# A change to a kernel

A Trainium2 kernel in raw Bass. Each change is traced through the code before it is run; then its result is given, and at the end why.

## The inputs

From the reference program:

~~~python
D_MODEL = 1024
BATCH = 1
SEQ = 512
DEPTH = 4
CTX_LEN = 256
GRID_W = 64
N_MIXERS = 3
EPS = 1e-6
GDN_HEAD_DIM = 128
GDN_QK_HEADS = D_MODEL // GDN_HEAD_DIM
GDN_V_HEADS = 2 * GDN_QK_HEADS
GDN_KEY_DIM = GDN_QK_HEADS * GDN_HEAD_DIM
GDN_VAL_DIM = GDN_V_HEADS * GDN_HEAD_DIM
GDN_CONV_DIM = 2 * GDN_KEY_DIM + GDN_VAL_DIM
GDN_IN_DIM = GDN_CONV_DIM + GDN_VAL_DIM + 4 * GDN_V_HEADS
GDN_CONV_WIDTH = 4
GDN_CHUNK = 64
LRU_WIDTH = D_MODEL
LRU_BLOCKS = 8
LRU_BLOCK = LRU_WIDTH // LRU_BLOCKS
LRU_CONV_WIDTH = 4
LRU_C = 8.0
ATT_HEAD_DIM = 64
ATT_Q_HEADS = D_MODEL // ATT_HEAD_DIM
ATT_KV_HEADS = ATT_Q_HEADS // 4
ATT_GROUP = ATT_Q_HEADS // ATT_KV_HEADS
ATT_Q_DIM = ATT_Q_HEADS * ATT_HEAD_DIM
ATT_KV_DIM = ATT_KV_HEADS * ATT_HEAD_DIM
ATT_IN_DIM = 2 * ATT_Q_DIM + 2 * ATT_KV_DIM
ATT_WINDOW = 128
ATT_BLOCK = 128
ROPE_BASE = 10000.0
N_GDN_LAYERS = (DEPTH + 2) // 3
N_LRU_LAYERS = (DEPTH + 1) // 3
N_ATT_LAYERS = DEPTH // 3
~~~

The reference program's inputs, by name, type and shape:

~~~text
x: float32 [1, 512, 1024]
c: float32 [1, 1024]
ctx: float32 [1, 256, 1024]
c_ctx: float32 [1024]
ada_w: float32 [4, 1024, 3072]
ada_b: float32 [4, 3072]
norm_pre: float32 [4, 1024]
norm_post: float32 [4, 1024]
gdn_w_in: float32 [2, 1024, 6208]
gdn_conv_w: float32 [2, 4, 4096]
gdn_a_log: float32 [2, 2, 16]
gdn_dt_bias: float32 [2, 2, 16]
gdn_g_norm: float32 [2, 128]
gdn_w_out: float32 [2, 2048, 1024]
lru_w_in: float32 [1, 1024, 2048]
lru_conv_w: float32 [1, 4, 1024]
lru_conv_b: float32 [1, 1024]
lru_w_ra: float32 [1, 2, 8, 128, 128]
lru_b_ra: float32 [1, 2, 1024]
lru_w_ri: float32 [1, 2, 8, 128, 128]
lru_b_ri: float32 [1, 2, 1024]
lru_lam: float32 [1, 2, 1024]
lru_w_out: float32 [1, 1024, 1024]
att_w_in: float32 [1, 1024, 2560]
att_sinks: float32 [1, 16]
att_w_out: float32 [1, 1024, 1024]
~~~

## The kernel

This version passes the check below. Parts that the changes do not touch are left out, as marked.

~~~python
from contextlib import ExitStack
import numpy as np
import concourse.bass as bass
from concourse import mybir
F32 = mybir.dt.float32
U32 = mybir.dt.uint32
BF16 = mybir.dt.bfloat16
ACT = mybir.ActivationFunctionType
ALU = mybir.AluOpType
AX = mybir.AxisListType
ds = bass.ds
D = 1024
# ... lines 13 to 16 left out
NT = T // P
# ... lines 18 to 20 left out
PARTS = ((0, CTX), (CTX, T))
GH = 8
# ... lines 23 to 25 left out
AKV, AGRP, AHD, WIN = 4, 4, 64, 128
# ... lines 27 to 67 left out
        self.sem, self.base = entry
        self.per, self.step, self.n = per, step, 0
        entry[1] += loops * per * step
    def at(self, h, k=None):
        k = self.per if k is None else k
        return h * (self.per * self.step) + (self.base + k * self.step)
# ... lines 74 to 83 left out
def build(nc, a):
    ctx = ExitStack()
    with ctx:
# ... lines 87 to 106 left out
        env.ps = ctx.enter_context(nc.psum_tensor("ps", [P, 8, 512], F32))
# ... lines 108 to 117 left out
        for l in range(LAYERS_RUN):
# ... lines 119 to 121 left out
            elif l % 3 == 1:
# ... lines 123 to 152 left out
def carve(env, specs):
    o, out = 0, {}
    for name, shape, *count in specs:
        n = int(np.prod(shape))
        views = []
        for _ in range(count[0] if count else 1):
# ... lines 159 to 161 left out
            elif len(shape) == 3:
# ... lines 163 to 172 left out
def start_phase(env):
# ... lines 174 to 218 left out
    def scalar(act):
# ... lines 220 to 223 left out
        act.copy(env.stat[:, 0, 0:16], c).then_inc(act_s.sem, 1)
# ... lines 225 to 236 left out
def ada_phase(env):
# ... lines 238 to 272 left out
    def scalar(act):
        with act.Fori(0, DEPTH) as h:
            for c in range(NCH):
                act.wait_ge(used.sem, used.at(h, c + 1))
                act.wait_ge(summed.sem, summed.at(h, c + 1 - 2))
                act.copy(v.part[:, c % 2], env.ps[:, c % 2, :]).then_inc(kept.sem, 1)
# ... lines 279 to 305 left out
def norm_phase(env, l):
# ... lines 307 to 340 left out
    def tensor(pe):
        pe.wait_ge(dv.sem, dv.at(0))
        for k in range(KD):
            for s, (t0, t1) in enumerate(((0, CT), (CT, NT))):
                if k >= 2:
                    pe.wait_ge((ev_c, ev_l)[s].sem, (ev_c, ev_l)[s].at(0, k - 1))
                for t in range(t0, t1):
# ... lines 348 to 351 left out
def project(pe, env, slot, banks):
    for b, (t0, t1) in zip(banks, PARTS):
        for k in range(KD):
            mm = pe.matmul(env.ps[:, b, 0:t1 - t0], env.W[:, slot, k, :], env.hT[:, k, t0:t1],
                           start=(k == 0), stop=(k == KD - 1))
    return mm
def ones_sum(pe, env, src, banks):
    for b, (t0, t1) in zip(banks, PARTS):
        mm = pe.matmul(env.ps[:, b, 0:t1 - t0], env.ones, src[:, t0:t1], start=True, stop=True)
    return mm
PADW = T + 6
PAD_AT = (2, 4 + CTX)
CONVW = T + 2
def conv(dve, acc, pad, w, sig, h):
    dve.tensor_scalar(acc[:, 0:CONVW], pad[:, 0:CONVW], w(0), None, ALU.mult).then_inc(sig.sem, 1)
    dve.wait_ge(sig.sem, sig.next(h))
    for j in range(1, 4):
        dve.scalar_tensor_tensor(acc[:, 0:CONVW], pad[:, j:j + CONVW], w(j), acc[:, 0:CONVW],
                                 ALU.mult, ALU.add).then_inc(sig.sem, 1)
        dve.wait_ge(sig.sem, sig.next(h))
class Seq:
    def __init__(self, env, name, keys, step=1, inner=None):
        if name not in env.counted:
            sem = env.ctx.enter_context(env.nc.semaphore(name))
            env.counted[name] = [sem, step]
            env.raised.append((sem, step))
        entry = env.counted[name]
        self.name, self.keys = name, list(keys)
        self.sem, self.base, self.step, self.n = entry[0], entry[1], step, 0
        self.place = {key: i for i, key in enumerate(self.keys)}
        self.units = {key[0] for key in self.keys} if inner is None else set(inner)
        entry[1] += step * len(self.keys)
    def at(self, *key):
        if key not in self.place:
            assert key[0] not in self.units, (self.name, key)
            return self.base
        return self.base + self.step * (self.place[key] + 1)
    def up(self, *key):
        assert self.keys[self.n] == key, (self.name, self.keys[self.n], key)
# ... lines 391 to 398 stand in the diff
BESIDE_E = {8: (0, 2, 4, 6, 8), 16: (0, 1, 2, 3, 8)}
COST = {"E": (0.5, 0.15, 0.15, 0.15), "0": (1,) * 8, "1": (2,) * 8, "G": (0.52,) * 3, "t": (0.26,) * 3, "k": (0.26,) * 3}
def fill_plan(last):
    plan, done, uses, before, last_in = {}, {}, [], {}, {}
    for n in range(-2, GU + 1):
        unit, tile = 0 <= n + 1 < GU, n < 2 * GH - 2
        fresh = unit and n >= 0
        short = last and n % 2 == 1
        steps, bank = [], 6
        def add(use, b, lo=0, hi=None):
            cost = COST[use[0]] if use[0] in COST else COST[use[1]] if use[0] in "XVZ" else ((1,), (2,))[int(use[1])]
            hi = len(cost) if hi is None else hi
            if lo == 0:
                before[n, use] = (b, last_in.get(b))
                last_in[b] = (n, use)
            first = max(CT, lo) if use == "G0" and short else lo
            steps.extend((use, i, len(cost), cost[i]) for i in range(first, hi))
        order = (["X1"] if short else ["X0", "X1"]) * tile
        wide = ["V0", "V1"] * fresh + ["Z0"] * (fresh and not last)
        order += (["o1"] if last else ["o0", "o1"]) * (0 <= n - 1 < GU)
        if unit:
            beside = order.pop(0) if tile else wide.pop(0)
            parts = BESIDE_E[8 if beside[1] == "0" else 16]
            for i in range(4):
                add(f"E{i}", bank)
                add(beside, 13 - bank, parts[i], parts[i + 1])
        order += wide
        if n == -2:
            order = ["X0", "X1", "V0", "V1"] + ["Z0"] * (not last) + ["Z1", "x0", "x1"]
        for use in order:
            add(use, bank)
            bank = 13 - bank
        normed = (["x1"] if short else ["x0", "x1"]) * (tile and n > -2)
        at = 0
        for use in normed:
            if fresh and last:
                add("Z1", bank, at, at + 3 - len(normed))
                at += 3 - len(normed)
                add(use, 13 - bank)
# ... lines 438 to 440 left out
        small = ["G0", "G1"] * tile + ["k0", "k1"] * (tile and n % 2) + ["t0", "t1"] * unit
        for i, use in enumerate(small):
# ... lines 443 to 449 left out
        evenly = sum(step[3] for step in steps if step[0][0] != "t") - sum(FILL[:2])
        share = max(evenly / sum(FILL[2:]), 0.5) + 0.001
        spent, goal, at = 0.0, 0.0, 0
        for p in range(POS):
            goal += 99 if p == POS - 1 else FILL[p] if p < 2 else FILL[p] * share
# ... lines 455 to 465 left out
def gdn_phase(env, l, j):
# ... lines 467 to 471 left out
    v = carve(env, [("pad", (2, PADW)), ("acc", (2, CONVW)), ("q", (T,)), ("k", (T,)), ("kS", (T,)), ("sq", (T,)),
                    ("vtok", (NT, P)), ("ktok", (NT, P)), ("sz", (2, T)), ("KK", (NT, P)), ("QK", (NT, P)),
                    ("OT", (2, T)), ("S", (2, P)), ("R", (2, P)), ("V", (2, P)), ("VK", (2, P)), ("offneg", (P,)),
                    ("NAT", (NT, P), 2), ("MF", (NT, P), 2), ("MT", (NT, P), 2), ("QKD", (NT, P), 4),
                    ("Xb", (NT, P), 2), ("NATb", (NT, P), 2), ("Mb", (NT, P), 2), ("MTb", (NT, P), 2), ("NLOb", (NT, P), 2), ("nidb", (P,)),
                    ("ELb", (T,)), ("ERb", (T,)), ("capb", (2, P)), ("table", (3 * NT * 2, 16))])
    XLb, NLLb = ([flat(t).bitcast(BF16)[:, i * T:(i + 1) * T].rearrange("p (c n) -> p c n", c=NT) for t in v.MF] for i in range(2))
    NAT, MF, MT, Xb, NATb, Mb, MTb = v.NAT, v.MF, v.MT, v.Xb, v.NATb, v.Mb, v.MTb
    QKD = [[v.QKD[2 * u + d] for d in range(2)] for u in range(2)]
    qdw = env.W[:, 3:6].rearrange("p a b c -> p (a b c)").rearrange("p (i c n) -> p i c n", i=4, c=NT)
    QD = [[qdw[:, 2 * u + d] for d in range(2)] for u in range(2)]
    plan, done, uses, before = fill_plan(last)
    U = range(GU)
    SLOTS = range(-2, GU + 1)
    TILES = range(-2, 2 * GH - 2)
    BOTH = range(2)
    seq = lambda name, keys, step=1: Seq(env, "gdn_" + name, keys, step)
    t_w = seq("t_w", [("w",)], 16)
    t_ld = seq("t_ld", [(k,) for k in ("dt0", "dt1", "al0", "al1")], 16)
    t_set = seq("t_set", [(k,) for k in ("sgn", "neg", "zero", "wpad", "r1", "r0f", "r0b", "pad", "xb0", "xb1", "el", "er", "erm0", "erm1", "off", "nid",
                                         "capf", "capb", "hot0", "hot1")])
    t_pad = seq("t_pad", [("w",)])
    t_mm = seq("t_mm", [(k,) for k in ("rows", "turn", "total")])
    t_dve = seq("t_dve", [(k,) for k in ("z0", "z1", "abs", "pos", "sp", "g", "gcf", "gcb", "lnb", "hi", "r1", "mid", "r2", "low", "tok0", "tok1",
                                         "kd0", "kd1", "kt0", "kt1", "neg")])
    t_act = seq("t_act", [(k,) for k in ("al", "e1", "l1", "eg", "neg0", "neg1", "kdec", "dch0", "dch1")])
    t_row = seq("t_row", [(d, k) for d in BOTH for k in range(7)], 16)
    wx = seq("w_x", [(n,) for n in TILES], 16)
    wv = seq("w_v", [(m,) for m in U], 16)
    wz = seq("w_z", [(m,) for m in U], 16)
    el = seq("el", [(m, i) for m in U for i in range(6)], 16)
    eg = seq("eg", [(m, d) for m in U for d in BOTH], 16)
    st = seq("st", [(m,) for m in U], 16)
    ad = Seq(env, "gdn_fill_done", uses, inner=range(GU - 2))
    aev = Seq(env, "gdn_fill_kept", uses, inner=range(GU - 2))
    natd = seq("nat", [(m, d) for m in U for d in BOTH])
    natb = seq("natb", [(m, d) for m in U for d in BOTH])
    nlo = seq("nlo", [(m, d, k) for m in U for d in BOTH for k in ("rest", "mid", "low")])
    minit = seq("minit", [(m, d, k) for m in U for d in BOTH for k in "mt"])
    inx = seq("inx", [(m, lv, d) for m in U for lv in range(LEVELS) for d in BOTH])
# ... lines 512 to 520 stand in the diff
    convx = seq("convx", [(n, i) for n in TILES for i in range(4)])
    convv = seq("convv", [(m, i) for m in U for i in range(4)])
    sx = seq("silu_x", [(n, i) for n in TILES for i in range(1 if last and n % 2 else 0, 2)])
    sv = seq("silu_v", [(m, i) for m in U for i in range(2)])
    sqx = seq("sqx", [(n,) for n in TILES])
    xrs = seq("x_rs", [(n,) for n in TILES])
    nrm = seq("nrm", [(n,) for n in TILES])
    kkn = seq("kkn", [(h,) for h in range(GH)])
    ksd = seq("ks", [(h,) for h in range(GH)])
    rks = seq("rks", [(m, s, d) for m in U for s in range(1, NT) for d in BOTH])
    rr = seq("rr", [(m, s, d) for m in U for s in range(1, NT) for d in BOTH])
    rv = seq("rv", [(m, s, d) for m in U for s in range(NT) for d in BOTH])
    out_at = lambda s: not last or s >= CT
    rve = seq("rve", [(m, s, d, k) for m in U for s in range(NT) for d in BOTH for k in "kv" if (s < NT - 1 if k == "k" else out_at(s))])
    ro = seq("ro", [(m, s, d) for m in U for s in range(NT) for d in BOTH])
    rue = seq("rue", [(m, s, d, k) for m in U for s in range(NT) for d in BOTH for k in "so" if (s < NT - 1 if k == "s" else out_at(s))])
    osq = seq("osq", [(m,) for m in U])
    ors = seq("o_rs", [(m,) for m in U])
    og = seq("og", [(m, i) for m in U for i in range(2)])
    ZC, KC_, QC, VC = 4096, 1024, 0, 2048
    BW = [1, 0] + list(range(NT - 1, CT - 1, -1))
    def chunk(d, s):
        return s if d == 0 else BW[s]
    first_seen = {}
    for s_ in range(NT):
        for d_ in BOTH:
            first_seen.setdefault(chunk(d_, s_), (s_, d_))
    def half_cols(t, s, par):
        return t.rearrange("p c (b two s) -> p c b two s", two=2, s=s)[:, :, :, par, :]
    def sc_col(kind, c, m, d):
        return v.table[:, (kind * NT + c) * 2 + d, m:m + 1]
    def unit(d, c):
        return env.ps[:, 2 * d + c // 3, (c % 3) * P:(c % 3 + 1) * P]
    def both_banks(d):
        return env.ps[:, 2 * d:2 * d + 2, 0:384]
    def halves(t):
        return t.rearrange("p (i c) n -> p i (c n)", i=2)
    def cols(c):
        return slice(c * P, (c + 1) * P)
# ... lines 560 to 563 left out
    R0, R1, R2, R3, R4, R5 = (flat(t) for t in (MF[0], MF[1], MT[0], MT[1], NAT[0], NAT[1]))
# ... lines 565 to 573 left out
    def sync(sp):
# ... lines 575 to 608 left out
        for n in SLOTS:
# ... lines 610 to 618 left out
            if n + 1 in TILES:
# ... lines 620 to 630 left out
    def tensor(pe):
        ps = env.ps
        pe.wait_ge(t_pad.sem, t_pad.at("w"))
        project(pe, env, 4, (0, 1)).then_inc(*t_mm.up("rows"))
        def table(p):
# ... lines 636 to 646 left out
            if p == POS - 1:
                pe.wait_ge(t_act.sem, t_act.at("dch1"))
                pe.wait_ge(t_dve.sem, t_dve.at("neg"))
        def fill(n, use, i, steps):
            m, part = max(n + 1, 0), int(use[1])
            b, prev = before[n, use]
            t0, t1 = PARTS[part % 2]
# ... lines 654 to 666 left out
            elif use[0] in "XVZ":
# ... lines 668 to 671 left out
                mm = pe.matmul(ps[:, b, 0:t1 - t0], env.W[:, slot, i, :], env.hT[:, i, t0:t1], start=(i == 0), stop=(i == KD - 1))
            elif use[0] in "ox":
# ... lines 674 to 677 left out
                mm = pe.matmul(ps[:, b, 0:t1 - t0], env.ones, v.sq[:, t0:t1], start=True, stop=True)
            else:
# ... lines 680 to 685 left out
                elif use[0] == "k":
# ... lines 687 to 693 left out
        def levels(m, p, sides=BOTH):
            if p == 2:
                for d in BOTH:
                    pe.wait_ge(natb.sem, natb.at(m, d))
                    pe.wait_ge(mtf.sem, mtf.at(m - 1, d))
# ... lines 699 to 702 left out
                    mm = pe.matmul(ps[:, 2 * d + 1, 0:384], env.identb[:],
                                   NATb[d].rearrange("p c (b two) -> p (c b) two", two=2)[:, :, 1 - d], start=True, stop=True)
                    mm.then_inc(*inx.up(m, 0, d))
            elif p < 15 and p % 2:
                lv = (p - 1) // 2
                s = 1 << lv
                for d in BOTH:
                    pe.wait_ge(inm.sem, inm.at(m, lv - 1, d, "t"))
                    mcol = half_cols(Mb[d], s, d)
                    for c in range(NT):
                        mm = pe.matmul(ps[:, 2 * d, c * 64:(c + 1) * 64].rearrange("p (b s) -> p b s", s=s),
                                       NATb[d][:, c], mcol[:, c], start=True, stop=True)
                    mm.then_inc(*inx.up(m, lv, d))
            elif p < 15:
                lv = (p - 2) // 2
                s = 1 << lv
                for d in BOTH:
                    pe.wait_ge(inxe.sem, inxe.at(m, lv, d))
                    xcol = half_cols(Xb[d], s, d)
                    tcol = half_cols(MTb[d], s, 1 - d)
                    for c in range(NT):
                        pe.matmul(ps[:, 2 * d + 1, c * 64:(c + 1) * 64].rearrange("p (b s) -> p b s", s=s),
                                  MTb[d][:, c], xcol[:, c], start=True, stop=True)
                        mm = pe.matmul(ps[:, 2 * d, c * 64:(c + 1) * 64].rearrange("p (b s) -> p b s", s=s),
                                       Xb[d][:, c], tcol[:, c], start=True, stop=True)
                    mm.then_inc(*iny.up(m, lv, d))
            elif p == 15:
                for d in BOTH:
                    pe.wait_ge(inm.sem, inm.at(m, LEVELS - 1, d, "t"))
                    pe.wait_ge(nlo.sem, nlo.at(m, d, "low"))
                    for c in range(NT):
                        for i, part in enumerate((NATb[d][:, c], v.NLOb[d][:, c], NLLb[d][:, c], v.nidb)):
                            pe.matmul(unit(d, c), part, Mb[d][:, c], start=(i == 0), stop=False)
                        mm = pe.matmul(unit(d, c), env.identb[:], env.identb[:], start=False, stop=True)
                    mm.then_inc(*rf.up(m, "r0", d))
            elif p == 16:
                for d in BOTH:
                    pe.wait_ge(xlo.sem, xlo.at(m, d))
                    for c in range(NT):
# ... lines 742 to 753 stand in the diff
                c = chunk(d, s)
                if p % 3 == 0:
                    pe.wait_ge(rue.sem, rue.at(m, s - 1, d, "o" if out_at(s - 1) else "s"))
                    pe.wait_ge(ksd.sem, ksd.at(m // 2))
                    pe.matmul(ps[:, 4 + d, 0:P], v.kS[:, cols(c)], v.S[:, d], start=True, stop=True).then_inc(*rks.up(m, s, d))
                elif p % 3 == 1:
                    if s == 0:
                        pe.wait_ge(mtf.sem, mtf.at(m, d))
                        pe.wait_ge(aev.sem, aev.at(m - 1, "t1"))
                        pe.wait_ge(rue.sem, rue.at(m - 1, NT - 1, d, "o"))
                    else:
                        pe.wait_ge(rr.sem, rr.at(m, s, d))
                    pe.matmul(ps[:, 4 + d, P:2 * P], MT[d][:, c], v.R[:, d] if s else v.vtok[:, c],
                              start=True, stop=True).then_inc(*rv.up(m, s, d))
                else:
                    pe.wait_ge(rve.sem, rve.at(m, s, d, "v" if out_at(s) else "k"))
                    if s < NT - 1:
                        if s == 0:
                            pe.wait_ge(aev.sem, aev.at(m // 2 * 2 - 1, "k1"))
                        mm = pe.matmul(ps[:, 4 + d, 2 * P:3 * P], v.ktok[:, c], v.VK[:, d], start=True, stop=True)
                    if not out_at(s):
                        mm.then_inc(*ro.up(m, s, d))
                        continue
                    pe.wait_ge(qkd.sem, qkd.at(m, d))
                    if s > 0:
                        pe.wait_ge(qdd.sem, qdd.at(m, d))
                        pe.matmul(ps[:, 4 + d, 3 * P:4 * P], v.S[:, d], QD[m % 2][d][:, c], start=True, stop=False)
                    pe.matmul(ps[:, 4 + d, 3 * P:4 * P], v.V[:, d], QKD[m % 2][d][:, c], start=(s == 0),
                              stop=True).then_inc(*ro.up(m, s, d))
        for n in SLOTS:
            for p in range(POS):
                if n == -2:
                    table(p)
                if n + 1 in U and p >= 2:
                    levels(n + 1, p, BOTH if p < POS - 1 else BOTH[:1])
                if n in U and 1 <= p <= 17:
                    scan(n, p)
                for use, i, steps in plan[n, p]:
                    fill(n, use, i, steps)
            if n + 1 in U:
                levels(n + 1, POS - 1, BOTH[1:])
    def scalar(act):
        ps = env.ps
# ... lines 797 to 819 left out
        def keep(n, use):
            m, part = max(n + 1, 0), int(use[1])
            b = before[n, use][0]
            t0, t1 = PARTS[part % 2]
            src = ps[:, b, 0:t1 - t0]
            three = ps[:, b, 0:384].rearrange("p (c n) -> p c n", n=P)
            padded = slice(PAD_AT[part % 2], PAD_AT[part % 2] + t1 - t0)
# ... lines 827 to 831 left out
            elif use[0] == "X":
                act.wait_ge(convx.sem, convx.at(n - 1, 3))
                act.copy(v.pad[:, 0, padded], src).then_inc(*aev.up(n, use))
            elif use[0] == "V":
                act.wait_ge(convv.sem, convv.at(m - 1, 3))
                act.wait_ge(ad.sem, ad.at(n - 1, "t1"))
                act.copy(v.pad[:, 1, padded], src).then_inc(*aev.up(n, use))
            elif use[0] == "Z":
                act.wait_ge(og.sem, og.at(m - 2, 1))
                act.activation(v.sz[:, m % 2, t0:t1], src, ACT.Silu).then_inc(*aev.up(n, use))
            elif use[0] == "G":
                if n % 2 == 0:
                    act.wait_ge(natd.sem, natd.at(n + 1, 1))
                else:
                    act.wait_ge(qkd.sem, qkd.at(n, 1))
                c = CT if part == 0 and q_from(n) else 0
                act.copy((v.KK if n % 2 == 0 else v.QK)[:, 3 * part + c:3 * part + 3], three[:, c:3]).then_inc(*aev.up(n, use))
            elif use[0] == "k":
                act.wait_ge(ro.sem, ro.at(n, NT - 2, 1))
                act.copy(v.ktok[:, 3 * part:3 * part + 3], three).then_inc(*aev.up(n, use))
            elif use[0] == "t":
                act.wait_ge(rr.sem, rr.at(n, NT - 1, 1))
                act.copy(v.vtok[:, 3 * part:3 * part + 3], three).then_inc(*aev.up(n, use))
            else:
                if use[0] == "x" and (part == 0 or q_from(n)):
                    hold(env, act)
                    act.preload_act_table_set(LNEXP)
                sc, e = (1.0 / P, 0) if use[0] == "o" else (1.0, 0) if n % 2 == 0 else (float(P), 1)
                act.activation(v.sq[:, t0:t1], src, ACT.Ln, scale=sc, bias=env.epsc[:, e:e + 1]).then_inc(*aev.up(n, use))
                if part == 1:
                    act.wait_ge(aev.sem, aev.at(n, use))
                    done_sig = ors.up(n - 1) if use[0] == "o" else xrs.up(n)
                    lo = LO if use[0] == "o" else q_from(n)
                    act.activation(v.sq[:, lo:T], v.sq[:, lo:T], ACT.Exp, scale=-0.5).then_inc(*done_sig)
        def levels(m, p):
            for d in BOTH:
                if p == 2:
                    act.wait_ge(natd.sem, natd.at(m, d))
                    act.copy(NATb[d], NAT[d]).then_inc(*natb.up(m, d))
                elif p < 15 and p % 2:
                    lv = (p - 1) // 2
                    s = 1 << lv
                    act.wait_ge(inx.sem, inx.at(m, lv, d))
                    act.copy(half_cols(Xb[d], s, d),
                             ps[:, 2 * d, 0:384].rearrange("p (c b s) -> p c b s", c=NT, s=s)).then_inc(*inxe.up(m, lv, d))
                elif p == 15:
                    act.wait_ge(rf.sem, rf.at(m, "r0", d))
                    act.copy(halves(Xb[d]), both_banks(d)).then_inc(*rev.up(m, 0, d))
# ... lines 880 to 885 stand in the diff
                act.wait_ge(rv.sem, rv.at(m, s, d))
                if s < NT - 1:
                    act.activation(v.VK[:, d], ps[:, 4 + d, P:2 * P], ACT.Copy,
                                   scale=sc_col(KDEC, c, m, d)).then_inc(*rve.up(m, s, d, "k"))
                if out_at(s):
                    act.copy(v.V[:, d], ps[:, 4 + d, P:2 * P]).then_inc(*rve.up(m, s, d, "v"))
        def silu_x(n):
            h = (n + 2) // 2
            act.wait_ge(convx.sem, convx.at(n, 3))
            act.wait_ge(ad.sem, ad.at(n - 1, "G1"))
            if n % 2 == 0:
                act.wait_ge(ad.sem, ad.at(n - 1, "k1"))
                act.wait_ge(ksd.sem, ksd.at(h - 1))
            else:
                act.wait_ge(qdd.sem, qdd.at(n, 1))
            for i, (t0, t1) in enumerate(PARTS):
                if t0 < q_from(n):
                    continue
                act.activation((v.k if n % 2 == 0 else v.q)[:, t0:t1], v.acc[:, 0, t0 + 2 * i:t1 + 2 * i],
                               ACT.Silu).then_inc(*sx.up(n, i))
        def silu_v(m):
            act.wait_ge(convv.sem, convv.at(m, 3))
            for i, (t0, t1) in enumerate(PARTS):
                act.activation(v.pad[:, 1, PAD_AT[i]:PAD_AT[i] + t1 - t0], v.acc[:, 1, t0 + 2 * i:t1 + 2 * i],
                               ACT.Silu).then_inc(*sv.up(m, i))
        for n in SLOTS:
            m = n + 1
            for p in range(POS):
                if n == -2:
                    table(p)
                if m in U and p >= 2:
                    levels(m, p)
                if n in U and p % 3 == 1 and p <= 16:
                    values(n, p // 3)
                if p == 9 and n in TILES:
                    silu_x(n)
                if p == 14 and m in U:
# ... lines 923 to 929 stand in the diff
        ps = env.ps
        dve.memset(sgn, 1.0).then_inc(*t_set.up("sgn"))
        dve.wait_ge(t_set.sem, t_set.at("sgn"))
        dve.memset(sgn[64:P], -1.0).then_inc(*t_set.up("neg"))
        dve.memset(env.stat[:, 6, 1:3], 0.0).then_inc(*t_set.up("zero"))
        dve.memset(wpad, 0.0).then_inc(*t_set.up("wpad"))
        dve.wait_ge(t_set.sem, t_set.at("wpad"))
        dve.wait_ge(t_w.sem, t_w.at("w"))
        dve.tensor_copy(wpad.rearrange("p k (g x) -> p k g x", g=4)[:, :, :, 0:16],
                        wraw.rearrange("p k (g x) -> p k g x", g=4)).then_inc(*t_pad.up("w"))
        dve.memset(R3[0:64], 1.0).then_inc(*t_set.up("r1"))
        dve.wait_ge(t_set.sem, t_set.at("r1"))
        dve.memset(R3[0:32].rearrange("p (c n) -> p c n", n=P)[:, :, 0:1], 0.0).then_inc(*t_set.up("r0f"))
        dve.memset(R3[32:64].rearrange("p (c n) -> p c n", n=P)[:, :, P - 1:P], 0.0).then_inc(*t_set.up("r0b"))
        dve.memset(v.pad, 0.0).then_inc(*t_set.up("pad"))
        dve.memset(Xb[0], 0.0).then_inc(*t_set.up("xb0"))
        dve.memset(Xb[1], 0.0).then_inc(*t_set.up("xb1"))
        dve.memset(v.ELb, 1.0).then_inc(*t_set.up("el"))
        dve.memset(v.ERb, 1.0).then_inc(*t_set.up("er"))
        dve.wait_ge(t_set.sem, t_set.at("er"))
        for d in BOTH:
            dve.memset(v.ERb[32 * d:32 * d + 3], -1.0).then_inc(*t_set.up(f"erm{d}"))
        dve.tensor_scalar(v.offneg, env.ident, -1.0, None, ALU.add).then_inc(*t_set.up("off"))
        dve.tensor_scalar(v.nidb, env.ident, -1.0, None, ALU.mult).then_inc(*t_set.up("nid"))
        dve.tensor_copy(v.capb[:, 0], env.cap_f).then_inc(*t_set.up("capf"))
        dve.tensor_copy(v.capb[:, 1], env.cap_b).then_inc(*t_set.up("capb"))
        dve.tensor_copy(hot[:, 0], env.ident[:, P - 1:P].broadcast_to([P, P])).then_inc(*t_set.up("hot0"))
        dve.tensor_copy(hot[:, 1], env.ident[:, 0:1].broadcast_to([P, P])).then_inc(*t_set.up("hot1"))
        dve.wait_ge(t_mm.sem, t_mm.at("rows"))
        dve.wait_ge(t_ld.sem, t_ld.at("al1"))
        for i, (t0, t1) in enumerate(PARTS):
            dve.tensor_scalar(R0[:, t0:t1], ps[:, i, 0:t1 - t0], sgn, dtc, ALU.mult, ALU.add).then_inc(*t_dve.up(f"z{i}"))
        dve.wait_ge(t_dve.sem, t_dve.at("z1"))
        dve.scalar_tensor_tensor(R1, R0, -1.0, R0, ALU.mult, ALU.max).then_inc(*t_dve.up("abs"))
        dve.wait_ge(t_dve.sem, t_dve.at("abs"))
        dve.tensor_scalar(R0, R0, 0.0, None, ALU.max).then_inc(*t_dve.up("pos"))
        dve.wait_ge(t_dve.sem, t_dve.at("pos"))
        dve.wait_ge(t_act.sem, t_act.at("l1"))
        dve.tensor_tensor(R0, R0, R1, ALU.add).then_inc(*t_dve.up("sp"))
# ... lines 969 to 997 left out
                              ps[:, 4 + d, 0:NT * 16].rearrange("p (c n) -> p c n", n=16), ALU.add).then_inc(*t_dve.up(f"kt{d}"))
        dve.wait_ge(t_act.sem, t_act.at("dch1"))
        dve.tensor_scalar(tab[:, NEG], tab[:, NEG], -1.0, None, ALU.mult).then_inc(*t_dve.up("neg"))
        dve.wait_ge(t_dve.sem, t_dve.at("neg"))
        convt = env.vec[:, 2 + j, :].rearrange("p (w t) -> p w t", w=4)
        def conv(i, tile, sig, key, lo):
            col = lambda w: convt[:, w, tile:tile + 1]
            acc, pad = v.acc[:, i], v.pad[:, i]
            lo = lo + 2 if lo else 0
            dve.tensor_scalar(acc[:, lo:CONVW], pad[:, lo:CONVW], col(0), None, ALU.mult).then_inc(*sig.up(key, 0))
            for w in range(1, 4):
                dve.wait_ge(sig.sem, sig.at(key, w - 1))
                dve.scalar_tensor_tensor(acc[:, lo:CONVW], pad[:, lo + w:w + CONVW], col(w), acc[:, lo:CONVW],
                                         ALU.mult, ALU.add).then_inc(*sig.up(key, w))
        def levels(m, p):
            if p == 1:
                for d in BOTH:
                    dve.wait_ge(kkn.sem, kkn.at(m // 2))
                    dve.wait_ge(aev.sem, aev.at(m - 1, ("E1", "E3")[d]))
                    dve.wait_ge(nlo.sem, nlo.at(m - 1, d, "low"))
                    dve.tensor_tensor(NAT[d], v.KK, QKD[m % 2][d], ALU.mult).then_inc(*natd.up(m, d))
            elif p < 15:
                lv = (p - 2) // 2
                s = 1 << lv
                for d in BOTH:
                    wide = lambda t: t.rearrange("p (b s) -> p b s", s=s).unsqueeze(1).broadcast_to([P, NT, 64 // s, s])
                    bank = lambda b: ps[:, b, 0:384].rearrange("p (c b s) -> p c b s", c=NT, s=s)
                    if lv == 0:
                        dve.wait_ge(minit.sem, minit.at(m, d, "t"))
                        dve.wait_ge(inx.sem, inx.at(m, 0, d))
                        src_m, src_t = bank(2 * d), bank(2 * d + 1)
                    else:
                        dve.wait_ge(iny.sem, iny.at(m, lv, d))
                        src_m, src_t = bank(2 * d + 1), bank(2 * d)
                    hold(env, dve)
                    dve.copy_predicated(half_cols(Mb[d], s, d), wide(env.m4[:, d, lv]), src_m).then_inc(*inm.up(m, lv, d, "m"))
                    hold(env, dve)
                    dve.copy_predicated(half_cols(MTb[d], s, 1 - d), wide(env.m4[:, 1 - d, lv]), src_t).then_inc(*inm.up(m, lv, d, "t"))
            elif p == 16:
# ... lines 1037 to 1047 stand in the diff
                    dve.tensor_tensor(QKD[m % 2][d][:, c:NT], QKD[m % 2][d][:, c:NT], v.QK[:, c:NT], ALU.mult).then_inc(*qkd.up(m, d))
        def scan(m, p):
            s = p // 3
            for d in BOTH:
                c = chunk(d, s)
                if p % 3 == 0:
                    dve.wait_ge(rks.sem, rks.at(m, s, d))
                    dve.scalar_tensor_tensor(v.R[:, d], ps[:, 4 + d, 0:P], sc_col(NEG, c, m, d), v.vtok[:, c],
                                             ALU.mult, ALU.add).then_inc(*rr.up(m, s, d))
                else:
                    dve.wait_ge(ro.sem, ro.at(m, s, d))
                    if s == 0:
                        dve.tensor_copy(v.S[:, d], ps[:, 4 + d, 2 * P:3 * P]).then_inc(*rue.up(m, s, d, "s"))
                    elif s < NT - 1:
                        dve.scalar_tensor_tensor(v.S[:, d], v.S[:, d], sc_col(DCH, c, m, d), ps[:, 4 + d, 2 * P:3 * P],
                                                 ALU.mult, ALU.add).then_inc(*rue.up(m, s, d, "s"))
                    if not out_at(s):
                        continue
                    ot = v.OT[:, m % 2, cols(c)]
                    if s == LO // P and d == 0:
                        dve.wait_ge(st.sem, st.at(m - 2))
                    if first_seen[c] == (s, d):
                        dve.tensor_copy(ot, ps[:, 4 + d, 3 * P:4 * P]).then_inc(*rue.up(m, s, d, "o"))
                    else:
                        dve.tensor_tensor(ot, ot, ps[:, 4 + d, 3 * P:4 * P], ALU.add).then_inc(*rue.up(m, s, d, "o"))
        def finish(m):
            ot = v.OT[:, m % 2, LO:T]
            dve.wait_ge(ors.sem, ors.at(m))
            dve.scalar_tensor_tensor(ot, ot, env.vec[:, 1, GN_ROW + j:GN_ROW + j + 1], v.sq[:, LO:T],
                                     ALU.mult, ALU.mult).then_inc(*og.up(m, 0))
            dve.wait_ge(og.sem, og.at(m, 0))
            dve.wait_ge(aev.sem, aev.at(vz(m - 1), "Z1"))
            dve.tensor_tensor(ot, ot, v.sz[:, m % 2, LO:T], ALU.mult).then_inc(*og.up(m, 1))
        for n in SLOTS:
            m = n + 1
            for p in range(POS):
                if p == 0 and n % 2 and m in U:
                    dve.wait_ge(aev.sem, aev.at(n - 1, "G1"))
                    dve.tensor_tensor(v.KK, v.KK, v.offneg.unsqueeze(1).broadcast_to([P, NT, P]), ALU.mult).then_inc(*kkn.up(m // 2))
                if m in U and (p in (1, 17) or (p >= 2 and p % 2 == 0)):
                    levels(m, p)
                if n in U and 2 <= p <= 17 and p % 3 != 1:
                    scan(n, p)
                if p == 7 and n in TILES:
                    h = (n + 2) // 2
                    dve.wait_ge(aev.sem, aev.at(n, "X1"))
                    dve.wait_ge(sx.sem, sx.at(n - 1, 1))
                    conv(0, h + (8 if n % 2 == 0 else 0), convx, n, q_from(n))
                if p == 9 and n - 1 in U:
                    finish(n - 1)
                if p == 13 and m in U:
# ... lines 1099 to 1105 stand in the diff
                    dve.tensor_tensor(t[:, lo:T], t[:, lo:T], v.sq[:, lo:T], ALU.mult).then_inc(*nrm.up(n))
    def gpsimd(pool):
        pool.wait_ge(t_set.sem, t_set.at("hot1"))
        pool.wait_ge(t_dve.sem, t_dve.at("neg"))
        idb = env.ident.unsqueeze(1).broadcast_to([P, NT, P])
        for n in SLOTS:
# ... lines 1112 to 1120 stand in the diff
                    pool.tensor_tensor(NAT[d], NAT[d], NATb[d], ALU.subtract).then_inc(*nlo.up(m, d, "rest"))
                    pool.wait_ge(nlo.sem, nlo.at(m, d, "rest"))
                    pool.tensor_copy(v.NLOb[d], NAT[d]).then_inc(*nlo.up(m, d, "mid"))
                    pool.wait_ge(nlo.sem, nlo.at(m, d, "mid"))
                    pool.tensor_tensor(NLLb[d], NAT[d], v.NLOb[d], ALU.subtract).then_inc(*nlo.up(m, d, "low"))
            if n in TILES:
                t = v.k if n % 2 == 0 else v.q
                pool.wait_ge(sx.sem, sx.at(n, 1))
                pool.wait_ge(og.sem, og.at(n - 1, 0))
                lo = q_from(n)
                pool.tensor_tensor(v.sq[:, lo:T], t[:, lo:T], t[:, lo:T], ALU.mult).then_inc(*sqx.up(n))
            if m in U:
                pool.wait_ge(nrm.sem, nrm.at(n if n % 2 else n - 1))
                pool.wait_ge(eg.sem, eg.at(m, 1))
                for d in BOTH:
                    qd = flat(QD[m % 2][d])[:, LO:T]
                    pool.tensor_tensor(qd, qd, v.q[:, LO:T], ALU.mult).then_inc(*qdd.up(m, d))
            if n % 2 and m in U:
                pool.wait_ge(rks.sem, rks.at(n, NT - 1, 1))
                pool.wait_ge(nrm.sem, nrm.at(n - 1))
                pool.tensor_copy(v.kS, v.k).then_inc(*ksd.up(m // 2))
            if n in U:
                pool.wait_ge(rue.sem, rue.at(n, NT - 1, 1, "o"))
                pool.wait_ge(nrm.sem, nrm.at(n))
                pool.wait_ge(og.sem, og.at(n - 1, 0))
                ot = v.OT[:, n % 2, LO:T]
                pool.tensor_tensor(v.sq[:, LO:T], ot, ot, ALU.mult).then_inc(*osq.up(n))
    return dict(sync=sync, tensor=tensor, scalar=scalar, vector=vector, gpsimd=gpsimd)
def lru_phase(env, l):
    a = env.a
    j = 0
    v = carve(env, [("pad", (PADW,), 2), ("acc", (CONVW,), 2), ("sg", (T,), 2), ("gt", (T,), 2), ("lam", (7, 16)), ("h0", (T,)), ("h1", (T,)),
                    ("r", (2, T), 2), ("i", (2, T), 2), ("t", (2, T), 2), ("a", (2, T), 2), ("gw", (4, P), 2)])
    N = range(LRU_N)
    seq = lambda name, keys, step=1: Seq(env, "lru_" + name, keys, step)
    per = lambda *inner: [(n,) + k for n in N for k in inner]
    one, two, four = [()], [(0,), (1,)], [(0,), (1,), (2,), (3,)]
    lamd = Sig(env, "lru_lam_dve", 17)
    lama = Sig(env, "lru_lam_act", 1)
# ... lines 1160 to 1179 left out
    def u_part(n, i):
        t0, t1 = PARTS[i]
        return v.acc[n % 2][:, ACC_AT[i]:ACC_AT[i] + t1 - t0]
# ... lines 1183 to 1212 left out
        ps = env.ps
# ... lines 1214 to 1235 left out
    def scalar(act):
        ps = env.ps
# ... lines 1238 to 1242 left out
        def keep_u(n):
            act.wait_ge(ud.sem, ud.at(n))
            act.wait_ge(cv.sem, cv.at(n - 2, 3))
            for i, (t0, t1) in enumerate(PARTS):
                act.copy(v.pad[n % 2][:, PAD_AT[i]:PAD_AT[i] + t1 - t0], ps[:, i, 0:t1 - t0]).then_inc(*pad.up(n, i))
        keep_u(0)
        act.wait_ge(lamd.sem, lamd.at(0))
        for n in N:
            act.wait_ge(zd.sem, zd.at(n))
            act.wait_ge(og.sem, og.at(n - 2, 1))
            for i, (t0, t1) in enumerate(PARTS):
                act.activation(v.sg[n % 2][:, t0:t1], ps[:, 2 + i, 0:t1 - t0], ACT.Silu).then_inc(*sgd.up(n, i))
            for g in range(4):
# ... lines 1256 to 1259 left out
                for i, (t0, t1) in enumerate(PARTS):
                    act.activation((v.r, v.i)[g % 2][n % 2][:, g // 2, t0:t1], ps[:, 4 + 2 * (g % 2) + i, 0:t1 - t0], ACT.Sigmoid,
# ... lines 1262 to 1273 left out
    def vector(dve):
# ... lines 1275 to 1317 left out
        def recur(n):
# ... lines 1319 to 1328 left out
            rev = lambda x, t0, t1: x[:, t0:t1][:, ::-1]
            dve.tensor_tensor_scan(rev(v.h1, 0, CTX), rev(A[:, 1], 0, CTX), rev(B[:, 1], 0, CTX), 0.0,
                                   ALU.mult, ALU.add).then_inc(*scn.up(n, 1))
            dve.wait_ge(scn.sem, scn.at(n, 1))
            dve.tensor_tensor_scan(rev(v.h1, CTX, T), rev(A[:, 1], CTX, T), rev(B[:, 1], CTX, T),
# ... lines 1334 to 1345 left out
    def gpsimd(pool):
        for n in N:
            for d in range(2):
                pool.wait_ge(sig.sem, sig.at(n, 2 * d + 1, 1))
                for i, (t0, t1) in enumerate(PARTS):
                    x = v.i[n % 2][:, d, t0:t1]
# ... lines 1352 to 1363 left out
        spent, goal, at = 0.0, 0.0, 0
# ... lines 1365 to 1377 left out
def att_phase(env, l):
# ... lines 1379 to 1386 left out
    seq = lambda name, keys, step=1: Seq(env, "att_" + name, keys, step)
    G = range(AKV)
    TILES = range(AKV * NT)
# ... lines 1390 to 1392 left out
    before = {}
    for g in G:
        for i, use in enumerate(ATT_USES):
# ... lines 1396 to 1403 left out
    blocks_of = [(n, i) for n in TILES for i in range(len(blocks(n % NT)))]
# ... lines 1405 to 1420 left out
    sed = seq("sink_arg", [(n,) for n in TILES])
    esd = seq("sink_exp", [(n,) for n in TILES])
    den = seq("den", [(n, k) for n in TILES for k in ("sum", "rec")])
    nrm = seq("prob", [(n, r) for n in TILES for r in range(AGRP)])
    tp = seq("turn", blocks_of)
    te = seq("turned", blocks_of)
    pv = seq("values", [(n,) for n in TILES])
    og = seq("gated", [(n,) for n in TILES])
# ... lines 1429 to 1446 left out
    def sync(sp):
        wk = a["att_w_in"][j].rearrange("(k p) n -> p k n", p=P)
        def load(g, kind):
# ... lines 1450 to 1452 left out
            for u in range(2):
# ... lines 1454 to 1456 left out
                elif kind == "Z":
# ... lines 1458 to 1475 left out
    def tensor(pe):
        ps = env.ps
        pe.wait_ge(cst.sem, cst.at("pdup1"))
        def fill(g, use, i, end):
# ... lines 1480 to 1484 left out
            if use[0] in "KQZ":
# ... lines 1486 to 1489 left out
                t0, t1 = PARTS[int(use[-1])]
                mm = pe.matmul(ps[:, b, 0:t1 - t0], env.W[:, slot, i, :], env.hT[:, i, t0:t1], start=(i == 0), stop=(i == KD - 1))
            elif use == "vt":
                mm = pe.transpose(ps[:, b, i * AHD:(i + 1) * AHD], v.kv[AHD:P, i * P:(i + 1) * P], env.ident[AHD:P, AHD:P])
            elif use[0] == "k":
# ... lines 1495 to 1561 left out
    def scalar(act):
        ps = env.ps
        def keep(g, use):
            act.wait_ge(ad.sem, ad.at(g, use))
            src = evict_source(use)
            if use[0] == "K":
                act.wait_ge(ad.sem, ad.at(g - 1, "vt"))
                act.copy(v.kv[:, lanes(use)], src).then_inc(*aev.up(g, use))
            elif use[0] == "Q":
                act.wait_ge(sc.sem, sc.at(ATT_STEP * (g - 1) - 1, 1))
                act.activation(v.q[g % 2][:, int(use[1]), lanes(use)], src, ACT.Copy, scale=SC).then_inc(*aev.up(g, use))
            elif use == "kd0":
                act.wait_ge(sc.sem, sc.at(ATT_STEP * (g - 1) - 1, 1))
                act.copy(v.k[g % 2][:, 0:CTX], src).then_inc(*aev.up(g, use))
            elif use == "vt":
                act.wait_ge(pv.sem, pv.at(NT * (g - 1) - 1))
                act.copy(v.vt[g % 2], ps[:, fill_bank(use), 0:NT * AHD].rearrange("p (t e) -> p t e", t=NT)).then_inc(*aev.up(g, use))
            else:
                act.wait_ge(og.sem, og.at(NT * (g - 1) - 1))
                act.copy(v.sz[g % 2][:, int(use[1]), lanes(use)], src).then_inc(*aev.up(g, use))
# ... lines 1582 to 1596 left out
        for p in SLOTS:
            if p in PAIRS:
                exps(p)
            for third in range(3):
# ... lines 1601 to 1603 left out
                for n, i in turns_at(p, third):
                    act.wait_ge(tp.sem, tp.at(n, i))
                    act.wait_ge(pv.sem, pv.at(n - 2))
                    act.copy(v.pt[n % 2][:, i], ps[:, 4, :]).then_inc(*te.up(n, i))
# ... lines 1608 to 1612 left out
        ps = env.ps
# ... lines 1614 to 1691 left out
def out_phase(env, l):
# ... lines 1693 to 1706 left out
    seq = lambda name, keys, step=1: Seq(env, "out_" + name, keys, step)
# ... lines 1708 to 1743 left out
        ps = env.ps
# ... lines 1745 to 1781 left out
    def scalar(act):
        ps = env.ps
        for n in range(4):
            act.wait_ge(gbm.sem, gbm.at(n))
            act.copy(gb[:, n // 2, (n % 2) * 512:(n % 2 + 1) * 512], ps[:, 4 + n, :]).then_inc(*gbe.up(n))
        drawn = [ysq.base, xsq.base]
        for stage, n in order:
# ... lines 1789 to 1799 left out
            elif stage == "X":
# ... lines 1801 to 1813 left out
    def vector(dve):
        ps = env.ps
# ... lines 1816 to 1822 left out
        for stage, n in order:
# ... lines 1824 to 1841 left out
            elif stage == "X":
# ... lines 1843 to 1876 left out
~~~

## The check

Each version is built for the chip and then run in the instruction-level simulator with its race detector on. The run must end, and the outputs must be finite and agree with the reference within bounds. A version can fail by a data race, a semaphore race, a deadlock, NaN or inf, wrong values, a read of memory that it has not written, or a refusal by the build. The simulator fills memory that was never written with NaN and refuses most reads of bytes that still belong to an earlier tile.

## Change 1, to the kernel above

~~~diff
--- before.py
+++ after.py
@@ -391,8 +391,8 @@
         self.n += 1
         return self.sem, self.step
 GU = 2 * GH
-POS = 18
-FILL = (9, 9, 4, 5, 5, 4, 5, 5, 3, 5, 5, 4, 5, 5, 4, 5, 6)
+POS = 19
+FILL = (9, 9, 4, 5, 5, 4, 5, 5, 3, 5, 5, 4, 5, 5, 4, 3, 5, 5)
 AFTER = {"x": 12, "G": 15, "k": 15, "t": POS - 1}
 FIRST = {"X0": 0, "X1": 1, "V0": 2, "V1": 4, "Z0": 6, "Z1": 8, "x0": 12, "x1": 12, "G0": 16, "G1": 16}
 SPLIT = {2: (8,), 4: (5, 6, 8), 6: (4, 5, 6, 7, 8)}
@@ -512,9 +512,10 @@
     inxe = seq("inxe", [(m, lv, d) for m in U for lv in range(1, LEVELS) for d in BOTH])
     iny = seq("iny", [(m, lv, d) for m in U for lv in range(1, LEVELS) for d in BOTH])
     inm = seq("inm", [(m, lv, d, k) for m in U for lv in range(LEVELS) for d in BOTH for k in "mt"])
-    rf = seq("rf", [(m, k, d) for m in U for k in ("r0", "t1", "t2") for d in BOTH])
-    rev = seq("rev", [(m, i, d) for m in U for i in range(2) for d in BOTH])
+    rf = seq("rf", [(m, k, d) for m in U for k in ("r0", "t1", "t2", "t3") for d in BOTH])
+    rev = seq("rev", [(m, i, d) for m in U for i in range(3) for d in BOTH])
     xlo = seq("xlo", [(m, d) for m in U for d in BOTH])
+    m1 = seq("m1", [(m, d) for m in U for d in BOTH])
     mtf = seq("mtf", [(m, d) for m in U for d in BOTH])
     qkd = seq("qkd", [(m, d) for m in U for d in BOTH])
     qdd = seq("qdd", [(m, d) for m in U for d in BOTH])
@@ -742,12 +743,19 @@
                         pe.matmul(unit(d, c), Xb[d][:, c], MTb[d][:, c], start=True, stop=False)
                         mm = pe.matmul(unit(d, c), XLb[d][:, c], MTb[d][:, c], start=False, stop=True)
                     mm.then_inc(*rf.up(m, "t1", d))
-            else:
-                for d in sides:
+            elif p == 17:
+                for d in BOTH:
                     pe.wait_ge(rev.sem, rev.at(m, 1, d))
+                    pe.wait_ge(m1.sem, m1.at(m, d))
                     for c in range(NT):
                         mm = pe.matmul(unit(d, c), Xb[d][:, c], Mb[d][:, c], start=False, stop=True, skip_group_check=True)
                     mm.then_inc(*rf.up(m, "t2", d))
+            else:
+                for d in sides:
+                    pe.wait_ge(rev.sem, rev.at(m, 2, d))
+                    for c in range(NT):
+                        mm = pe.matmul(unit(d, c), Xb[d][:, c], MTb[d][:, c], start=True, stop=True)
+                    mm.then_inc(*rf.up(m, "t3", d))
         def scan(m, p):
             s = p // 3 if p != 1 else 0
             for d in BOTH:
@@ -880,6 +888,9 @@
                 elif p == 16:
                     act.wait_ge(rf.sem, rf.at(m, "t1", d))
                     act.copy(halves(Mb[d]), both_banks(d)).then_inc(*rev.up(m, 1, d))
+                elif p == 17:
+                    act.wait_ge(rf.sem, rf.at(m, "t2", d))
+                    act.copy(halves(MTb[d]), both_banks(d)).then_inc(*rev.up(m, 2, d))
         def values(m, s):
             for d in BOTH:
                 c = chunk(d, s)
@@ -923,7 +934,7 @@
                     silu_v(m)
                 for use in done[n, p]:
                     keep(n, use)
-                if p == 16 and m in U:
+                if p == 17 and m in U:
                     hold(env, act)
                     act.preload_act_table_set(LNEXP)
     def vector(dve):
@@ -1037,11 +1048,15 @@
                 for d in BOTH:
                     dve.wait_ge(rev.sem, rev.at(m, 0, d))
                     dve.tensor_tensor(halves(XLb[d]), both_banks(d), halves(Xb[d]), ALU.subtract).then_inc(*xlo.up(m, d))
+            elif p == 17:
+                for d in BOTH:
+                    dve.wait_ge(rf.sem, rf.at(m, "t1", d))
+                    dve.wait_ge(rv.sem, rv.at(m - 1, NT - 1, d))
+                    dve.tensor_tensor(halves(MT[d]), halves(MTb[d]), both_banks(d), ALU.add).then_inc(*m1.up(m, d))
             else:
                 for d in BOTH:
-                    dve.wait_ge(rf.sem, rf.at(m, "t2", d))
-                    dve.wait_ge(rv.sem, rv.at(m - 1, NT - 1, d))
-                    dve.tensor_tensor(halves(MT[d]), halves(MTb[d]), both_banks(d), ALU.add).then_inc(*mtf.up(m, d))
+                    dve.wait_ge(rf.sem, rf.at(m, "t3", d))
+                    dve.tensor_tensor(halves(MT[d]), halves(MT[d]), both_banks(d), ALU.add).then_inc(*mtf.up(m, d))
                 for d in BOTH:
                     dve.wait_ge(aev.sem, aev.at(m - 1 if m % 2 == 0 else m - 2, "G1"))
                     c = LO // P
@@ -1099,7 +1114,7 @@
                     dve.wait_ge(aev.sem, aev.at(vz(n), "V1"))
                     dve.wait_ge(sv.sem, sv.at(m - 1, 1))
                     conv(1, 16 + m, convv, m, 0)
-                if p == 15 and n in TILES:
+                if p == 14 and n in TILES:
                     t = v.k if n % 2 == 0 else v.q
                     dve.wait_ge(xrs.sem, xrs.at(n))
                     lo = q_from(n)
@@ -1112,9 +1127,8 @@
             m = n + 1
             if m in U:
                 for d in BOTH:
-                    pool.wait_ge(rf.sem, rf.at(m - 1, "t2", d))
+                    pool.wait_ge(rf.sem, rf.at(m - 1, "t3", d))
                     pool.tensor_copy(Mb[d], idb).then_inc(*minit.up(m, d, "m"))
-                    pool.wait_ge(mtf.sem, mtf.at(m - 1, d))
                     pool.tensor_copy(MTb[d], idb).then_inc(*minit.up(m, d, "t"))
                 for d in BOTH:
                     pool.wait_ge(natb.sem, natb.at(m, d))
~~~

### Trace

1. The diff, hunk by hunk.
   - `POS` 18 to 19, `FILL` 17 to 18 entries; `AFTER["t"]` becomes 18.
   - `rf` gains "t3", `rev` gains index 2, and `m1` is new.
   - Tensor: p == 17 makes t2 for both sides with an added `m1` wait. p == 18 makes t3 from `Xb` and `MTb` into banks 2d and 2d+1.
   - Scalar: p == 17 copies those banks to `MTb`.
   - Scalar: the table preload moves from 16 to 17.
   - Vector: p == 17 writes `MT = MTb + banks` after "t1". p == 18 adds the t3 banks.
   - Vector: the `nrm` step moves from p 15 to p 14.
   - Pool: `minit` waits on "t3", and the separate `mtf` wait goes.

2. Position counts. `FILL` has 18 entries for p = 0..17, and p = 18 takes `goal += 99`, so no index leaves the tuple. Old sum: 93. New sum: 95. On the vector queue the guard `p in (1, 17) or (p >= 2 and p % 2 == 0)` admits 16, 17 and 18. Inside, 16 and 17 have their own branches, and only 18 reaches the `else`. On scalar, p = 18 matches no branch. On tensor, p = 17 runs with BOTH, p = 18 with side 0 and then, after the loop, side 1.

3. Key orders of `Seq.up`. `rf` expects (m, r0, 0), (m, r0, 1), t1, t2, t3; PE issues at 15, 16, 17, 18 in that order, giving 8 increments per unit. `rev` expects i = 0, 1, 2, each with d = 0, 1; scalar issues at 15, 16, 17. `m1` and `mtf` rise by two per unit on the vector queue. Each semaphore has one raising engine and one order, so these counts close.

4. Arithmetic. After t1 the banks hold R·M, with R in `Xb` plus `XLb`. `m1` stores M + RM. t2 has `start=False` and adds R·(RM), with RM in bf16 from `Mb`; the banks hold RM + R²M. Scalar stores that in `MTb`. t3 has `start=True` and gives R²M + R³M. `MT` ends as M + RM + R²M + R³M, one residual term more than before. No term is counted twice, because t3 overwrites the banks.

5. Does t2 destroy the banks before `m1` has read them? PE waits `m1.at(m, d)` first. Does t3 overwrite them before scalar has read them? PE waits `rev.at(m, 2, d)`. Does the next unit's p == 2 overwrite before the last add? `pe.wait_ge(mtf.sem, mtf.at(m - 1, d))` is printed there. All three writes follow their readers.

6. `MTb` and `Mb` lifetimes. Scalar's new write of `MTb` waits t2; t2 waits `m1`, which had read `MTb`, and PE's t1 reads came earlier in order (the Trainium skill, on the tensor engine, says matmuls complete in program order). Pool refills `Mb` and `MTb` after t3 of m−1: t2 has read `Mb`, t3 has read `MTb`, and `m1` precedes t2. The removed `mtf` wait leaves no reader of `MTb`, since the final add now reads `MT`.

7. `MT` write-after-read. `m1` for m waits `rv.at(m - 1, NT - 1, d)`, count for s = 5, raised by the scan at p = 16. For m = 1 that is unit 0's last value product. PE reaches it before its own p = 17 wait on `m1`; it needs `rr(0, 5, d)`, raised by vector at p = 15. No cycle. The p = 18 add reads `MT` written by the same engine; it waits t3, hence rev 2, t2 and `m1`, which orders the pair.

8. Moved `nrm`. At p = 14 vector runs `levels(14)` and `scan(14)` first, so `inm` for the last level and `rue` for s = 4 are up before the block on `xrs(n)`. Scalar's p = 15 needs r0, which PE can issue. Scalar's p = 16 needs t1, and t1 needs `xlo` from vector's p = 16. So the keep of x1 must lie at p ≤ 15, the same bound as when the wait stood at p = 15. PE's scan at 16 needs `rr` from vector's p = 15, but the fills of p = 15 precede it. The lines that place x1 (438 to 440, 443 to 449, 455 to 465) are left out, so its position cannot be shown; nothing printed closes a cycle.

9. Who reads banks 2d and 2d+1 after t1? Scalar at p = 16: `act.wait_ge(rf.sem, rf.at(m, "t1", d))`, then `act.copy(halves(Mb[d]), both_banks(d))`. Vector at p = 17: `dve.wait_ge(rf.sem, rf.at(m, "t1", d))`, then the add over `both_banks(d)`. Is there an edge between them? Vector's other wait is `rv(m - 1, 5, d)`, raised by PE after `rr(m - 1, 5, d)`; PE takes no `rev 1` wait before it. Vector's earlier waits at p = 16 are on `rev 0`, before t1. Scalar's copy waits nothing of `m1`. For m = 0 the `rv` wait is the base value and holds back nothing, so both engines are released by the same increment.

10. Was the pair ordered earlier? The old add waited "t2", and PE issues t2 only after `rev.at(m, 1, d)`, so scalar's read had ended. The other shared reads keep one reader at a time: vector's `XLb` subtraction waits `rev 0`, and `iny` comes after `inxe`. In the scan, `rks` waits for "o" even though `S` only needs "s", which guards the whole bank. The new `m1` read drops that order.

11. Does a read against a read matter? The Trainium skill's PSUM page says that two different engines on one bank and quadrant at once raise a collision, reads against reads included, with wrong data for the readers. Both accesses cover all 128 partitions and columns 0:384 of banks 2d and 2d+1. For m ≥ 1 the extra scan product may separate them in time, but no semaphore does.

12. The preload move. Scalar's new p = 17 work is a plain copy, and the preload still falls after it and before the next slot. New operands: t3 takes bf16 SBUF operands and writes PSUM in fp32; the scalar copy reads PSUM and writes SBUF; `m1` has one PSUM input. All are legal.

13. Weighing. Values, counts and buffer reuse close. The open item is the unordered pair on banks 2d and 2d+1 between scalar's `Mb` copy and vector's `m1` add, released together for m = 0. The forecast is a PSUM bank conflict. The doubt is whether the check counts two reads as one; a deadlock through unseen fill placement ranks well behind.

Verdict before the run: it fails with a data race (chance of passing: 42 in 100).

### Result

The version failed with a data race.

~~~text
PsumBankConflict: PSUM bank conflict (core 0): DVE READ(ps) and the earlier Activation READ(ps) both use PSUM bank 0, partitions 0-31, and nothing orders them: the earlier instruction is Activation instruction #97 and engine DVE is only synchronized with Activation instructions through #94.
Prior Instruction I-23639 : ACT TensorCopy wait:S[gdn_rf]>=4 out=[dt.bfloat16@arena_set+45360:[[60704, 128], [1, 768]]] in=[dt.float32@ps_set:[[4096, 128], [512, 2], [1, 384]]]  update:S[gdn_rev]++1
Current Instruction I-29820 : DVE TensorTensor wait:S[gdn_rv]>=1 out=[dt.float32@arena_set+16536:[[30352, 128], [1, 768]]] in=[dt.bfloat16@arena_set+46896:[[60704, 128], [1, 768]], dt.float32@ps_set:[[4096, 128], [512, 2], [1, 384]]] op=AluOpType.add  update:S[gdn_m1]++1
~~~

## Trying a fix

Step 9 found this: Activation's `gdn_rf` >= 4 is unit 0, side 0's "t1"; DVE's `gdn_rv` >= 1 is only `rv`'s base. The repair orders the `m1` read after scalar's `Mb` copy: vector waits `rev` index 1 instead of "t1".

~~~diff
--- before.py
+++ after.py
@@ -1051,5 +1051,5 @@
             elif p == 17:
                 for d in BOTH:
-                    dve.wait_ge(rf.sem, rf.at(m, "t1", d))
+                    dve.wait_ge(rev.sem, rev.at(m, 1, d))
                     dve.wait_ge(rv.sem, rv.at(m - 1, NT - 1, d))
                     dve.tensor_tensor(halves(MT[d]), halves(MTb[d]), both_banks(d), ALU.add).then_inc(*m1.up(m, d))
~~~

`rev.at(m, 1, d)` is raised by the scalar copy that itself waited for "t1", so the new wait covers both PE's write and scalar's read. Scalar's p = 16 copy needs `xlo`, which vector raises before p = 17, and t2 already waits for both readers, so no cycle forms. No count changes. The remaining risk is a fault behind this one, such as the unseen placement of x1 against the moved `nrm`; a pass is likelier. Chance of passing: 84 in 100.

The patched version passed the check.

The patch cures the fault: vector's add now follows scalar's copy by a real edge, and the run, though not on a chip, ends without the conflict. It gives up only the overlap of those two reads on one side's banks; the third term and the moved `nrm` stay. No second place needs mending: the add at p == 18 waits "t3", which PE issues after `rev.at(m, 2, d)`. The `nrm` hunk was not tested alone.

## Why change 1 failed

The deciding rule is stated by the message and by the Trainium skill's PSUM page: two engines may not access one bank and quadrant together, two reads included. Before the change the vector add waited on "t2", which PE issues only after `rev.at(m, 1, d)`. That page measured error 1004 and wrong data for colliding ScalarE and VectorE readers, so a run on a chip would go wrong when the reads overlap.

The trace in hindsight. The forecast was right. Step 9 decided it by finding both readers released by one t1 increment with no edge between them; step 10 named the lost order through t2, and step 11 applied the read-against-read rule.

Step 2 is false in "Old sum: 93. New sum: 95.": the entries add to 88 and 90. The finding does not depend on them. Step 4 says that t2 adds, but it does not weigh the written-bits. Three chunks share a bank, and t1 has `start=True` for each of them; by the zero-region rule of the PSUM page each such matmul clears the bits of the whole bank, so t2's `start=False` would overwrite the first two chunks of a bank and add only on the third. The sum in step 4 is therefore not shown for those two chunks. These flags of t1 and t2 stood before the change and have no part in the conflict reported.

Step 8 rested on left-out lines for where x1 is placed. The patched version passes with the same `nrm` move, which settles that deadlock doubt for the simulator. The message settles the doubt in step 13 over whether two reads count as a conflict.

To carry over. When an access to a PSUM bank is moved to an earlier semaphore, list every access by another engine to the same bank and quadrant that may then be in flight, reads included, and find the chain of waits that orders the two, checking the first unit, where waits on the previous unit fall to their base value.
